# A change to a kernel

A Trainium2 kernel in Tile. Each change is traced through the code before it is run; then its result is given, and at the end why.

## The inputs

From the reference program:

~~~python
D_MODEL = 1024
BATCH = 1
SEQ = 2048
DEPTH = 2
N_A_LAYERS = DEPTH // 2
N_B_LAYERS = DEPTH - N_A_LAYERS
HEAD_DIM = 128
GDN_HEADS = D_MODEL // HEAD_DIM
GDN_DK = HEAD_DIM
GDN_DV = HEAD_DIM
GDN_WIDTH = GDN_HEADS * HEAD_DIM
CONV_K = 4
CHUNK = 64
FOX_HEADS = D_MODEL // HEAD_DIM
FOX_WIDTH = FOX_HEADS * HEAD_DIM
Q_BLOCK = 128
EPS = 1e-6
kernel_name = "yoco_gdn_fox_hybrid"
_drawn_inputs = setup_inputs
def setup_inputs(seed: int = 0) -> dict:
    key = jax.random.key(seed)
    ks = jax.random.split(key, 24)
    D, W, H = D_MODEL, GDN_WIDTH, GDN_HEADS
    nA, nB = N_A_LAYERS, N_B_LAYERS
    def nrm(k, shape, fan_in):
        return jax.random.normal(k, shape, jnp.float32) * (fan_in ** -0.5)
    def gain(k, shape):
        return 1.0 + 0.05 * jax.random.normal(k, shape, jnp.float32)
    dt = jnp.exp(jax.random.uniform(ks[5], (nA, H), jnp.float32, math.log(1e-3), math.log(1e-1)))
    return {
        "x": jax.random.normal(ks[0], (BATCH, SEQ, D), jnp.float32),
        "gdn_pre_norm": gain(ks[1], (nA, D)),
        "gdn_w_in": nrm(ks[2], (nA, D, 4 * W + 2 * H), D),
        "gdn_conv_w": nrm(ks[3], (nA, CONV_K, 3 * W), CONV_K),
        "gdn_a_log": jnp.log(jax.random.uniform(ks[4], (nA, H), jnp.float32, 1.0, 16.0)),
        "gdn_dt_bias": dt + jnp.log(-jnp.expm1(-dt)),
        "gdn_o_norm": gain(ks[6], (nA, GDN_DV)),
        "gdn_w_out": nrm(ks[7], (nA, W, D), W),
        "gdn_post_norm": gain(ks[8], (nA, D)),
        "kv_norm": gain(ks[9], (D,)),
        "kv_w": nrm(ks[10], (D, 2 * FOX_WIDTH + FOX_HEADS), D),
        "kv_forget_bias": 1.0 + 0.5 * jax.random.normal(ks[11], (FOX_HEADS,), jnp.float32),
        "kv_k_norm": gain(ks[12], (HEAD_DIM,)),
        "fox_pre_norm": gain(ks[13], (nB, D)),
        "fox_w_in": nrm(ks[14], (nB, D, 2 * FOX_WIDTH), D),
        "fox_q_norm": gain(ks[15], (nB, HEAD_DIM)),
        "fox_w_out": nrm(ks[16], (nB, FOX_WIDTH, D), FOX_WIDTH),
        "fox_post_norm": gain(ks[17], (nB, D)),
    }
def setup_inputs(seed=0):
    import zlib
    import numpy as np
    out = dict(_drawn_inputs(seed))
    spreads = {}
    factors = {'kv_k_norm': 3.379, 'fox_q_norm': 3.12}
    for name, (base, spread) in spreads.items():
        noise = np.random.default_rng([zlib.crc32(name.encode()), seed]).standard_normal(out[name].shape)
        drawn = base * np.exp(spread * noise) if base else spread * noise
        out[name] = __import__('jax').numpy.asarray(drawn.astype(out[name].dtype))
    for name, factor in factors.items():
        out[name] = (out[name] * factor).astype(out[name].dtype)
    return out
~~~

## The kernel

This version passes the check below. Parts that the changes do not touch are left out, as marked.

~~~python
import math
from contextlib import ExitStack
import concourse.bass as bass
import concourse.tile as tile
from concourse import mybir
from concourse.masks import make_identity
from concourse._compat import with_exitstack
F32 = mybir.dt.float32
F32R = mybir.dt.float32r
BF16 = mybir.dt.bfloat16
I32 = mybir.dt.int32
AF = mybir.ActivationFunctionType
ALU = mybir.AluOpType
PSUM = bass.MemoryType.PSUM
DRAM = bass.MemoryType.DRAM
P = 128
L = 2048
D = 1024
H = 8
KT = D // P
EPS = 1e-6
# ... lines 22 to 26 left out
C_KVN = 105
C_FPN = 113
C_KN = 121
C_QN = 122
def f(ap):
    return ap.bitcast(F32)
class K:
    pass
def setup(k, ins):
    nc, cp = k.nc, k.cp
    k.ident = cp.tile([P, P], F32, name="ident")
# ... lines 38 to 44 left out
    sb0 = sp.enter_context(k.tc.tile_pool(name="sb0", bufs=1, side="left"))
# ... lines 46 to 52 left out
    rows = sb0.tile([P, P], F32, name="rows")
# ... lines 54 to 61 left out
    k.cols = cp.tile([P, P], F32, name="cols")
    with k.tc.tile_pool(name="ps0", bufs=1, space=PSUM) as pp:
        pt = pp.tile([P, P], F32, name="pt0")
# ... lines 65 to 69 left out
    k.qns = cp.tile([P, 1], F32, name="qns")
    nc.vector.tensor_scalar(out=k.qns, in0=k.cols[:, C_QN:C_QN + 1], scalar1=SCALE, scalar2=None, op0=ALU.mult)
def softplus(k, pool, t, shape, nm):
    nc = k.nc
    def tl(s):
        return pool.tile(shape, F32, tag="sp_" + s, name=f"sp_{s}_{nm}")
    a = tl("a")
    nc.vector.scalar_tensor_tensor(out=a, in0=t, scalar=-1.0, in1=t, op0=ALU.mult, op1=ALU.max)
    e = tl("e")
    nc.scalar.activation(e, a, AF.Exp, scale=-1.0)
    u = tl("u")
    nc.vector.tensor_scalar(out=u, in0=e, scalar1=1.0, scalar2=None, op0=ALU.add)
    lnu = tl("l")
    nc.scalar.activation(lnu, u, AF.Ln)
    d = tl("d")
    nc.vector.tensor_scalar(out=d, in0=u, scalar1=1.0, scalar2=None, op0=ALU.subtract)
    z = tl("z")
    nc.vector.tensor_scalar(out=z, in0=d, scalar1=0.0, scalar2=None, op0=ALU.is_equal)
    nc.vector.tensor_tensor(out=d, in0=d, in1=z, op=ALU.add)
    r = tl("r")
    nc.vector.reciprocal(r, d)
    nc.vector.tensor_tensor(out=r, in0=r, in1=lnu, op=ALU.mult)
    nc.vector.tensor_tensor(out=r, in0=r, in1=z, op=ALU.add)
    nc.vector.tensor_tensor(out=r, in0=r, in1=e, op=ALU.mult)
    sp = tl("o")
    nc.vector.scalar_tensor_tensor(out=sp, in0=t, scalar=0.0, in1=r, op0=ALU.max, op1=ALU.add)
    return sp
def rsqrt(k, out, x, n):
    k.nc.gpsimd.tensor_tensor(out=out, in0=x, in1=k.mhalf[:, :n], op=ALU.pow)
def split(k, hi, lo, src, eng=None):
    i = k.nc.scalar.copy(hi, src)
    (eng or k.nc.vector).tensor_tensor(out=lo, in0=src, in1=f(hi), op=ALU.subtract)
    return i.ins
def mm3(nc, out, ah, al, bh, bl, start, stop):
# ... lines 104 to 110 stand in the diff
    U = G * CH
    def pool(st, name, bufs, side, **kw):
        return st.enter_context(tc.tile_pool(name=name, bufs=bufs, side=side, **kw))
    c1 = pool(chain, "gc1", 1, "left")
    c2 = pool(chain, "gc2", 2, "left")
    ps = pool(chain, "gcs", 2, "left", space=PSUM)
    pd = pool(chain, "gcd", 2, "left", space=DRAM)
    p1 = pool(proj_, "gp1", 1, "right")
    p2 = pool(proj_, "gp2", 2, "right")
    pm = pool(proj_, "gpm", 2, "right", space=PSUM)
    pq = pool(proj_, "gpq", 2, "right", space=PSUM)
    w_in = ins["gdn_w_in"][0]
    x = ins["x"][0]
    wab = p1.tile([P, KT, P], F32R, name="wab")
    wab_f = p1.tile([P, KT, 16], F32, name="wab_f")
    wz = p1.tile([P, P], F32, name="wab_z")
    nc.gpsimd.memset(wz, 0.0)
    nc.gpsimd.tensor_copy(wab, wz.unsqueeze(1).to_broadcast([P, KT, P]))
    nc.sync.dma_start(wab_f, w_in[:, 4 * D:4 * D + 16].rearrange("(t p) c -> p t c", p=P))
    nc.scalar.copy(wab[:, :, 0:16], wab_f)
    nc.vector.tensor_tensor(out=wab[:, :, 16:32], in0=wab_f, in1=f(wab[:, :, 0:16]), op=ALU.subtract)
    dtb = p1.tile([P, H], F32, name="dtb")
    nc.sync.dma_start(dtb, ins["gdn_dt_bias"].to_broadcast([P, H]))
    alog = p1.tile([P, H], F32, name="alog")
    nc.sync.dma_start(alog, ins["gdn_a_log"].to_broadcast([P, H]))
    negA = p1.tile([P, H], F32, name="negA")
    nc.scalar.activation(negA, alog, AF.Exp)
    nc.vector.tensor_scalar(out=negA, in0=negA, scalar1=-1.0, scalar2=None, op0=ALU.mult)
    halo = p1.tile([P, 24, 3], F32, name="halo")
    nc.gpsimd.memset(halo, 0.0)
    S = c1.tile([P, H, P], F32, name="S")
    nc.gpsimd.memset(S, 0.0)
    Tn = c1.tile([P, U, 64], F32, name="Tn")
    nc.gpsimd.memset(Tn, 0.0)
    NB = 4 * U
    NG = P // NB
    NS = 32 // NG
    unit = c1.tile([P, NS, 32], F32, name="unit")
    nc.gpsimd.memset(unit, 0.0)
    for cg in range(NG):
        un = unit[cg * NB:(cg + 1) * NB]
        nc.gpsimd.affine_select(out=un, in_=un, pattern=[[-NG, NS], [1, 32]], compare_op=ALU.not_equal,
# ... lines 153 to 158 stand in the diff
        nc.sync.dma_start(w_d[ct, 0], f(wh))
        nc.sync.dma_start(w_d[ct, 1], f(wl))
    def bc(ap, n):
        return ap.unsqueeze(1).to_broadcast([ap.shape[0], n, ap.shape[-1]])
    def prep(qt):
        t0 = qt * TB
        q_ = f"q{qt}"
        xts = []
        xss = p2.tile([P, 4], F32, tag="xss", name=f"xss_{q_}")
        for tt in range(4):
            xt = p2.tile([P, D], F32, tag="x", bufs=4, name=f"x_{q_}_{tt}")
            with tc.high_priority() if qt == 0 else ExitStack():
                nc.sync.dma_start(xt, x[t0 + tt * P:t0 + (tt + 1) * P, :])
            junk = p1.tile([P, D], BF16, tag="junk", name=f"jx_{q_}_{tt}")
            nc.scalar.activation(junk, xt, AF.Square, accum_out=xss[:, tt:tt + 1])
            xts.append(xt)
        if qt == 0:
            for ct, pool_, tag, shape in ((H, c1, "Ai", [P, 32, 32]), (0, c2, "attn", [P, U, P])):
                wr = pool_.tile(shape, F32, tag=tag, name=f"wr0_{ct}").rearrange("p a b -> p (a b)")
                first[ct] = wr = wr.rearrange("p (t c) -> p t c", c=P)
                nc.sync.dma_start(wr, w_in[:, ct * P:(ct + 1) * P].rearrange("(t p) c -> p t c", p=P))
        xrs = p2.tile([P, 4], F32, tag="xrs", name=f"xrs_{q_}")
        step = 1 if qt == 0 else 4
        for tt in range(0, 4, step):
            some = slice(tt, tt + step)
            nc.vector.tensor_scalar(out=xss[:, some], in0=xss[:, some], scalar1=1.0 / D, scalar2=EPS, op0=ALU.mult,
                                    op1=ALU.add)
            rsqrt(k, xrs[:, some], xss[:, some], step)
        for tt in range(4):
# ... lines 188 to 190 left out
        def turn(kt):
            pt = pm.tile([P, TB], F32, tag="tr", name=f"ptx_{q_}_{kt}")
            for tt in range(4):
                nc.tensor.transpose(out=pt[:, tt * P:(tt + 1) * P], in_=xts[tt][:, kt * P:(kt + 1) * P],
                                    identity=k.ident)
            g = k.cols[:, C_PRE + kt:C_PRE + kt + 1]
            nc.scalar.activation(xh[kt], pt, AF.Copy, scale=g)
            nc.vector.scalar_tensor_tensor(out=xl[kt], in0=pt, scalar=g, in1=f(xh[kt]),
                                           op0=ALU.mult, op1=ALU.subtract)
        def decay():
# ... lines 201 to 222 left out
            gh = p2.tile([P, CH, H], F32R, tag="gh", name=f"gh_{q_}")
            nc.vector.tensor_copy(gh, g)
            gl = p2.tile([P, CH, H], F32R, tag="gl", name=f"gl_{q_}")
            nc.vector.tensor_tensor(out=gl, in0=g, in1=f(gh), op=ALU.subtract)
            pg = pq.tile([P, 2, CH * H], F32, tag="kkq", name=f"pg_{q_}")
# ... lines 228 to 238 left out
            return beta, gh, gl, eg, neg
        if qt > 0:
            for kt in range(KT):
                turn(kt)
            return [xh, xl, *decay()]
        state = [xh, xl]
        turns.extend((lambda kt=kt: turn(kt)) for kt in range(KT))
        turns.append(lambda: state.extend(decay()))
        return state
    def project(qt, hg, state, tiles):
        xh, xl = state[:2]
        q_ = f"q{qt}"
        gn = f"{q_}g{hg}"
        kqs, vRs, kds, late = [], [], [], []
        At = c2.tile([P, U, P], F32, tag="At", name=f"At_{gn}")
        attn = c2.tile([P, U, P], F32, tag="attn", name=f"attn_{gn}")
        zT = c2.tile([P, G, TB], F32, tag="zT", name=f"zT_{gn}")
        rq = c2.tile([P, U], F32, tag="rq", name=f"rq_{gn}")
        brk2 = c2.tile([P, U], F32, tag="brk2", name=f"brk2_{gn}")
        def wsplit(col, nm):
            ct = col // P
            wh = p2.tile([P, KT, P], F32R, tag="wh", bufs=4, name=f"wh_{nm}")
            wl = p2.tile([P, KT, P], F32R, tag="wl", bufs=4, name=f"wl_{nm}")
# ... lines 262 to 267 stand in the diff
            else:
                wr = p2.tile([P, D], F32, tag="x", bufs=4, name=f"wr_{nm}").rearrange("p (t c) -> p t c", c=P)
                nc.sync.dma_start(wr, w_in[:, col:col + P].rearrange("(t p) c -> p t c", p=P))
            nc.scalar.copy(wh, wr)
            for i in range(0, KT, 2):
                nc.gpsimd.tensor_tensor(out=wl[:, i:i + 2], in0=wr[:, i:i + 2], in1=f(wh[:, i:i + 2]), op=ALU.subtract)
            kept.append((ct, wh, wl))
            if len(kept) > 2:
                keep()
            return wh, wl
        def proj(col, nm):
            wh, wl = wsplit(col, nm)
            pp = pm.tile([P, TB], F32, tag="mm", name=f"pp_{nm}")
            if turns:
                turns.pop(0)()
            for kt in range(KT):
                if len(turns) > 1:
                    turns.pop(0)()
                mm3(nc, pp, wh[:, kt, :], wl[:, kt, :], xh[kt], xl[kt], kt == 0, kt == KT - 1)
                if kt == 6 and len(pend) > 1:
                    pend.pop(0)()
                yield
            if turns:
                turns.pop(0)()
            return pp
        def decays(h, E):
            rg = p1.tile([P, 2, CH, P], F32R, tag="rg", name=f"rg_{q_}_{h}")
# ... lines 295 to 304 left out
        for hl in range(G):
            h = hg * G + hl
            us = slice(hl * CH, (hl + 1) * CH)
            kq = c2.tile([P, CH, 2, P], F32, tag="kq", bufs=4, name=f"kq_{q_}_{h}")
# ... lines 309 to 339 left out
                    th = p2.tile([P, TB], F32, tag="th", bufs=3, name=f"th_{nm}")
# ... lines 341 to 349 left out
                        pt = pm.tile([P, CH, P], F32, tag="tr", name=f"pt_{nm}")
# ... lines 351 to 354 left out
                                junk = p2.tile([P, P], BF16, tag="junk2", name=f"j_{nm}_{c}")
# ... lines 356 to 388 left out
        for hl in range(G):
# ... lines 390 to 393 left out
            th = p2.tile([P, TB], F32, tag="th", bufs=3, name=f"thz_{q_}_{h}")
# ... lines 395 to 428 left out
        px = ps.tile([P, U, 32], F32, tag="sc", name=f"px_{gn}")
# ... lines 430 to 438 left out
        py = ps.tile([P, U, 32], F32, tag="sc", name=f"py_{gn}")
# ... lines 440 to 480 left out
                R = c2.tile([P, P], F32, tag="R", bufs=3, name=f"R_{un}")
# ... lines 482 to 513 left out
            s1 = c1.tile([P, U], F32, tag="s1", name=f"s1_{gn}")
# ... lines 515 to 517 left out
            s2 = c1.tile([P, U], F32, tag="s2", name=f"s2_{gn}")
            rsqrt(k, s2, s1, U)
            nc.vector.tensor_tensor(out=s2, in0=s2, in1=rq, op=ALU.mult)
        for hl in range(G):
# ... lines 522 to 535 left out
    pend = []
    state = prep(0)
    sides = []
# ... lines 539 to 554 left out
H_LAG = 3
def weave(main, sides, to_end=False):
# ... lines 557 to 569 left out
class Wout:
    def __init__(self, k, nm, oT_d, st, side, raw=None):
        self.k, self.nm, self.oT = k, nm, oT_d
        self.p2 = st.enter_context(k.tc.tile_pool(name=nm + "2", bufs=2, side=side))
        self.raw = raw or (lambda name: self.p2.tile([P, D], F32, tag="wr", bufs=3, name=name))
        self.two = []
    def open2(self, st, side):
        tc, nm = self.k.tc, self.nm
        self.p1 = st.enter_context(tc.tile_pool(name=nm + "1", bufs=1, side=side))
        self.py = st.enter_context(tc.tile_pool(name=nm + "y", bufs=2, side=side))
        self.pm = st.enter_context(tc.tile_pool(name=nm + "m", bufs=4, side=side, space=PSUM))
    def weights(self, w, post, ahead=()):
        k, nm, p1 = self.k, self.nm, self.p1
        nc = k.nc
        self.wh, self.wl = [t[0] for t in ahead], [t[1] for t in ahead]
        for kt in range(len(ahead), KT):
# ... lines 586 to 597 left out
        k, p2, nc = self.k, self.p2, self.k.nc
# ... lines 599 to 605 left out
    def run(self, res, out, rstd=None):
        k, nm, py, wh, wl, pb = self.k, self.nm, self.py, self.wh, self.wl, self.pb
        nc = k.nc
        def sums(tt):
            return [self.pm.tile([P, 512], F32, tag="mm", name=f"pp{nm}_{tt}_{hf}") for hf in range(2)]
# ... lines 611 to 613 left out
        def finish(tt, pps):
            n = f"{nm}_{tt}"
            rows = slice(tt * P, (tt + 1) * P)
            xr = py.tile([P, D], F32, tag="xr", name="xr" + n)
            nc.sync.dma_start(xr, res[rows, :])
            ss = py.tile([P, 2], F32, tag="ss", name="ss" + n)
            y = py.tile([P, D], F32, tag="y", name="y" + n)
            for hf in range(2):
                cs = slice(hf * 512, hf * 512 + 512)
                nc.scalar.activation(y[:, cs], pps[hf], AF.Square, accum_out=ss[:, hf:hf + 1])
            s1 = py.tile([P, 1], F32, tag="s1", name="s1" + n)
            nc.vector.tensor_tensor(out=s1, in0=ss[:, 0:1], in1=ss[:, 1:2], op=ALU.add)
            nc.vector.tensor_scalar(out=s1, in0=s1, scalar1=1.0 / D, scalar2=EPS, op0=ALU.mult, op1=ALU.add)
            rs = py.tile([P, 1], F32, tag="rs", name="rs" + n)
            rsqrt(k, rs, s1, 1)
            for hf in range(2):
                cs = slice(hf * 512, hf * 512 + 512)
                nc.vector.scalar_tensor_tensor(out=y[:, cs], in0=pps[hf], scalar=rs, in1=pb[:, cs],
                                               op0=ALU.mult, op1=ALU.mult)
                add = nc.gpsimd if tt < L // P - 1 or rstd is not None else nc.vector
                add.tensor_tensor(out=y[:, cs], in0=y[:, cs], in1=xr[:, cs], op=ALU.add)
                nc.sync.dma_start(out[rows, cs], y[:, cs])
            if rstd is not None:
                for hf in range(2):
                    nc.scalar.activation(xr[:, hf * 512:hf * 512 + 512], y[:, hf * 512:hf * 512 + 512], AF.Square,
                                         accum_out=ss[:, hf:hf + 1])
                nc.vector.tensor_tensor(out=s1, in0=ss[:, 0:1], in1=ss[:, 1:2], op=ALU.add)
                nc.vector.tensor_scalar(out=s1, in0=s1, scalar1=1.0 / D, scalar2=EPS, op0=ALU.mult, op1=ALU.add)
                rsqrt(k, rstd[:, tt:tt + 1], s1, 1)
        early = 5
        two = [(self.two[tt], sums(tt)) for tt in range(2)]
        for kt in range(early):
            for t in two:
                for hf in range(2):
                    product(t, kt, hf)
                    yield
        for tt in range(L // P):
            t = two[tt] if tt < 2 else (self.load(tt), sums(tt))
            for hf in range(2):
                for kt in range(early if tt < 2 else 0, KT):
                    product(t, kt, hf)
                    yield
            if tt > 0:
# ... lines 657 to 820 stand in the diff
        self.k = k
        self.pa = st.enter_context(k.tc.tile_pool(name="aa", bufs=2, side="right"))
    def run(self, dram, oT_d, stl, str_, w_out, then):
        k, pa = self.k, self.pa
        kT_d, qT_d, v_d, z_d, c_d = dram
        nc, tc = k.nc, k.tc
        NT = L // P
        p1 = stl.enter_context(tc.tile_pool(name="a1", bufs=1, side="left"))
        p2 = stl.enter_context(tc.tile_pool(name="a2", bufs=2, side="left"))
        pv = str_.enter_context(tc.tile_pool(name="a3", bufs=2, side="right"))
        pp_o = str_.enter_context(tc.tile_pool(name="ao", bufs=2, side="right", space=PSUM))
        pp_t = str_.enter_context(tc.tile_pool(name="at", bufs=3, side="right", space=PSUM))
        pp_s = str_.enter_context(tc.tile_pool(name="as", bufs=3, side="right", space=PSUM))
        self.ahead = []
        self.raw = lambda name: p2.tile([P, 2, D], F32, tag="cd", name=name)[:, 0]
        def ahead():
            def half(pool, tag, w, bufs=None):
                nn[0] += 1
                kw = {"bufs": bufs} if bufs else {}
                return pool.tile([P, w], F32R, tag=tag, name=f"wa{nn[0]}", **kw)[:, 0:512]
            nn = [0]
            for kt in range(KT):
                if kt % 2 == 0:
                    wr = p2.tile([P, 2, D], F32, tag="cd", name=f"wra{kt}")
                    nc.sync.dma_start(wr, w_out[kt * P:(kt + 2) * P, :].rearrange("(t p) c -> p t c", p=P))
# ... lines 846 to 976 left out
                    nm = p2.tile([P, 1], F32, tag="nm", name="nm" + n2)
# ... lines 978 to 989 left out
            pt = pp_t.tile([P, 512], F32, tag="pt", name=f"pt{n}")
# ... lines 991 to 993 left out
            ph = pv.tile([P, 512], F32R, tag="ph", bufs=A_AHEAD + 2, name=f"ph{n}")
# ... lines 995 to 1028 left out
        for i, (h, g, j) in enumerate(steps):
# ... lines 1030 to 1043 left out
            if i > len(steps) - A_LEAD and (i - len(steps) + A_LEAD) % 2 == 1:
                next(out_w, None)
# ... lines 1046 to 1050 left out
            ph, pl, cs = ws[i]
            vh, vl = vals[h, j // 4]
            vs = slice(j % 4 * P, j % 4 * P + P)
            mm3(nc, po[:, cs], vh[:, vs], vl[:, vs], ph[:, cs], pl[:, cs], j == 0, j == 4 * g + 3)
            if j == 4 * g + 3:
                ot = pv.tile([P, 512], F32, tag="ot", name=f"ot{h}_{g}")
                nc.vector.tensor_tensor(out=ot, in0=po, in1=gT, op=ALU.mult)
                nc.sync.dma_start(oT_d[h, :, g * 512:g * 512 + 512], ot)
A_LEAD = 22
A_KV = {"k": 5, "v": 6}
A_AHEAD = 3
@with_exitstack
def tile_yoco(ctx, tc, *args):
    ins = dict(zip(_INS, args[:-1]))
    out = args[-1]
    k = K()
    k.nc, k.tc = tc.nc, tc
    k.cp = ctx.enter_context(tc.tile_pool(name="const", bufs=1, side="left"))
    dp = ctx.enter_context(tc.tile_pool(name="dram", bufs=1, space=DRAM))
# ... lines 1070 to 1075 stand in the diff
    chain, proj_, wo, sa, ar, sb, al, ar2, wf, wf2 = (ExitStack() for _ in range(10))
    w1 = []
# ... lines 1078 to 1111 stand in the diff
            w2.append(Wout(k, "wf", o2, wf, "left", at.raw))
        w2[0].two.append(w2[0].load(len(w2[0].two)))
    at.run(dram, o2, al, ar2, ins["fox_w_out"][0], load_w2)
    w2 = w2[0]
    ar2.close()
    w2.open2(wf2, "right")
    w2.weights(ins["fox_w_out"][0], ins["fox_post_norm"], at.ahead)
    for _ in w2.run(h_d, out[0]):
        pass
    wf2.close()
    ar.close()
    wf.close()
    al.close()
_INS = ["x", "gdn_pre_norm", "gdn_w_in", "gdn_conv_w", "gdn_a_log", "gdn_dt_bias", "gdn_o_norm", "gdn_w_out",
        "gdn_post_norm", "kv_norm", "kv_w", "kv_forget_bias", "kv_k_norm", "fox_pre_norm", "fox_w_in", "fox_q_norm",
        "fox_w_out", "fox_post_norm"]
_OUTS = [((1, L, D), "float32")]
def kernel(**inputs):
# ... lines 1130 to 1136 left out
    for name in _INS:
        a = _np.ascontiguousarray(inputs[name])
        arrays[f"in_{name}_dram"] = a
        args.append(nc.dram_tensor(f"in_{name}_dram", a.shape, _mybir.dt.from_np(a.dtype), kind="ExternalInput").ap())
    for i, (shape, dtype) in enumerate(_OUTS):
        dt = _mybir.dt.from_np(_np.dtype(dtype))
        args.append(nc.dram_tensor(f"out_{i}_dram", shape, dt, kind="ExternalOutput").ap())
# ... lines 1144 to 1147 left out
~~~

## The check

Each version is built for the chip and then run in the instruction-level simulator with its race detector on. The run must end, and the outputs must be finite and agree with the reference within bounds. A version can fail by a data race, a semaphore race, a deadlock, NaN or inf, wrong values, a read of memory that it has not written, or a refusal by the build. The simulator fills memory that was never written with NaN and refuses most reads of bytes that still belong to an earlier tile. Tile gives a tile its slot at its first write; tiles of one tag take their slots in the order in which the code first writes them, while other ready work may be reordered; a deadlock over slots is found when the kernel is built.

## Change 1, to the kernel above

~~~diff
--- before.py
+++ after.py
@@ -104,7 +104,7 @@
     nc.tensor.matmul(out, ah, bh, start=start, stop=False)
     nc.tensor.matmul(out, ah, bl, start=False, stop=False)
     nc.tensor.matmul(out, al, bh, start=False, stop=stop)
-def gdn(k, ins, oT_d, chain, proj_, after_proj):
+def gdn(k, ins, oT_d, chain, proj_, after_proj, wg_d):
     nc, tc = k.nc, k.tc
     NQ, TB, CH = 4, 512, 4
     G = 2
@@ -153,6 +153,19 @@
                                 fill=1.0, base=-cg, channel_multiplier=0)
     w_d = pool(chain, "gwd", 1, "left", space=DRAM).tile([32, 2, P, KT, P], F32, name="w_d")
     kept = []
+    gained = [(i, kt) for i in range(4) for kt in range(KT)]
+    count = [0]
+    def gain():
+        count[0] += 1
+        if count[0] % 3 or not gained:
+            return
+        i, kt = gained.pop(0)
+        wn, base, col = (("kv_w", 0, C_KVN), ("fox_w_in", 0, C_FPN), ("kv_w", D, C_KVN), ("fox_w_in", D, C_FPN))[i]
+        w = ins[wn] if wn == "kv_w" else ins[wn][0]
+        wr = p2.tile([P, D], F32, tag="x", bufs=4, name=f"wgr{i}_{kt}")
+        nc.sync.dma_start(wr, w[kt * P:(kt + 1) * P, base:base + D])
+        nc.scalar.activation(wr, wr, AF.Copy, scale=k.cols[:, col + kt:col + kt + 1])
+        nc.sync.dma_start(wg_d[i, kt], wr)
     turns, first = [], {}
     def keep():
         ct, wh, wl = kept.pop(0)
@@ -262,6 +275,7 @@
             if qt > 0:
                 nc.sync.dma_start(f(wh), w_d[ct, 0])
                 nc.sync.dma_start(f(wl), w_d[ct, 1])
+                gain()
                 return wh, wl
             if ct in first:
                 wr = first.pop(ct)
@@ -657,164 +671,304 @@
                 finish(*last)
             last = (tt, t[1])
         finish(*last)
-FORGET = 11
+PRODUCTS = ("P1", "P6", "P7", "P5", "P2", "P4", "P3")
 class Shared:
-    def __init__(self, k, ins, dram, st):
+    KINDS = ("k", "q", "v", "z")
+    BLOCKS = (((0, 0), (1, 1)), ((2, 2), (3, 0), (4, 1)), ((5, 2), (6, 0), (7, 1)))
+    def __init__(self, k, ins, dram, wg_d, st):
         tc = k.tc
-        self.k, self.ins = k, ins
+        self.k, self.ins, self.wg = k, ins, wg_d
         self.kT, self.qT, self.v, self.z, self.c = dram
+        self.a1 = st.enter_context(tc.tile_pool(name="sA", bufs=1, side="left"))
         self.p1 = st.enter_context(tc.tile_pool(name="s1", bufs=1, side="left"))
         self.p2 = st.enter_context(tc.tile_pool(name="s2", bufs=2, side="left"))
         self.ph = st.enter_context(tc.tile_pool(name="sh", bufs=2, side="left", space=PSUM))
-        self.hT = {}
+        self.rows = {}
+        self.quads = {}
     def open2(self, st):
         tc = self.k.tc
-        self.q1 = st.enter_context(tc.tile_pool(name="t1", bufs=1, side="right"))
-        self.q2 = st.enter_context(tc.tile_pool(name="t2", bufs=2, side="right"))
-        self.pm = st.enter_context(tc.tile_pool(name="tm", bufs=2, side="right", space=PSUM))
-        self.pr = st.enter_context(tc.tile_pool(name="tr", bufs=2, side="right", space=PSUM))
-    def hprep(self, tb, h_d):
+        def pool(name, bufs, **kw):
+            return st.enter_context(tc.tile_pool(name=name, bufs=bufs, side="right", **kw))
+        self.rw = pool("tw", 3)
+        self.tt = pool("tt", 1)
+        self.rg = pool("tg", 3)
+        self.a2 = pool("tA", 1)
+        self.q1 = pool("t1", 1)
+        self.q2 = pool("t2", 2)
+        self.py = pool("ty", 3, space=PSUM)
+        self.px = pool("tx", 3, space=PSUM)
+    def prep(self, p, slot, h_d):
         k, p1, p2 = self.k, self.p1, self.p2
         nc = k.nc
-        hh = p2.tile([P, KT, 512], F32R, tag="hh", name=f"hh{tb}")
-        hl = p2.tile([P, KT, 512], F32R, tag="hl", name=f"hl{tb}")
-        for i in range(4):
-            tt = tb * 4 + i
-            ht = p2.tile([P, D], F32, tag="ht", name=f"ht{tt}")
+        q = {}
+        for i in range(2):
+            tt = 2 * p + i
+            ht = p2.tile([P, D], F32, tag="ht", bufs=1, name=f"ht{tt}")
             nc.sync.dma_start(ht, h_d[tt * P:(tt + 1) * P, :])
             nc.vector.tensor_scalar(out=ht, in0=ht, scalar1=k.hrs[:, tt:tt + 1], scalar2=None, op0=ALU.mult)
             for kg in range(2):
-                pt = self.ph.tile([P, 4, P], F32, tag="ht", name=f"pth{tt}_{kg}")
+                pt = self.ph.tile([P, 4, P], F32, tag="tr", name=f"pth{tt}_{kg}")
                 for j in range(4):
                     kt = kg * 4 + j
                     nc.tensor.transpose(out=pt[:, j, :], in_=ht[:, kt * P:(kt + 1) * P], identity=k.ident)
-                dh = hh[:, kg * 4:kg * 4 + 4, i * P:(i + 1) * P]
-                nc.scalar.copy(dh, pt)
-                nc.vector.tensor_tensor(out=hl[:, kg * 4:kg * 4 + 4, i * P:(i + 1) * P], in0=pt, in1=f(dh),
-                                        op=ALU.subtract)
+                q[i, kg] = p2.tile([P, 4, P], F32, tag=f"q{i}{kg}", name=f"q{p}_{i}{kg}")
+                nc.scalar.copy(q[i, kg], pt)
                 yield
-        self.hT[tb] = (hh, hl)
-    KINDS = (("k", "kv_w", 0, C_KVN), ("q", "fox_w_in", 0, C_FPN), ("v", "kv_w", D, C_KVN), ("z", "fox_w_in", D, C_FPN))
-    def wsplit(self, i, half):
+        pool = self.a2 if slot == 2 else self.a1
+        def parts(src, name):
+            hi = pool.tile([P, 4, P], F32R, tag=f"h{name}_{slot}", name=f"h{name}_{p}")
+            lo = pool.tile([P, 4, P], F32R, tag=f"l{name}_{slot}", name=f"l{name}_{p}")
+            split(k, hi, lo, src)
+            self.rows[name, slot] = hi, lo
+        def both(out, a, b, op):
+            nc.gpsimd.tensor_tensor(out=out, in0=a, in1=b, op=op)
+        s1 = p2.tile([P, 4, P], F32, tag="s1", name=f"s1_{p}")
+        both(s1, q[1, 0], q[1, 1], ALU.add)
+        parts(q[0, 0], "P1")
+        yield
+        both(q[1, 0], q[0, 0], q[1, 0], ALU.subtract)
+        both(q[0, 0], s1, q[0, 0], ALU.subtract)
+        parts(q[0, 0], "P6")
+        yield
+        parts(q[1, 0], "P7")
+        yield
+        parts(s1, "P5")
+        yield
+        parts(q[0, 1], "P2")
+        yield
+        parts(q[1, 1], "P4")
+        yield
+        both(q[0, 1], q[0, 1], q[0, 0], ALU.subtract)
+        parts(q[0, 1], "P3")
+        yield
+    def forget_weights(self):
         k = self.k
         nc = k.nc
-        kind, wn, base, gcol = self.KINDS[i // 4]
-        w = self.ins[wn] if wn == "kv_w" else self.ins[wn][0]
-        col = base + (i % 4) * 256
-        nm = f"{kind}{i % 4}_{half}"
-        pool = (self.p1, self.q1)[i % 2] if i else self.p1
-        n = 256 + (H if i == FORGET else 0)
-        wh = pool.tile([P, KT, 256 + H], F32R, tag="wh", name=f"wh_{nm}")[:, :, 0:n]
-        wl = pool.tile([P, KT, 256 + H], F32R, tag="wl", name=f"wl_{nm}")[:, :, 0:n]
+        self.wf = self.q1.tile([P, 12, P], F32R, name="wf")
+        wz = self.q2.tile([P, 2, 512], F32, tag="cc", bufs=4, name="wfz")
+        nc.gpsimd.memset(wz[:, 0, 0:P], 0.0)
+        nc.gpsimd.tensor_copy(self.wf, wz[:, 0, 0:P].unsqueeze(1).to_broadcast([P, 12, P]))
+        wr = wz[:, 1, 0:12 * H].rearrange("p (t h) -> p t h", h=H)
+        nc.sync.dma_start(wr[:, 0:KT], self.ins["kv_w"][:, 2 * D:2 * D + H].rearrange("(t p) c -> p t c", p=P))
+        for kt in range(KT):
+            nc.vector.tensor_scalar(out=wr[:, kt], in0=wr[:, kt], scalar1=k.cols[:, C_KVN + kt:C_KVN + kt + 1],
+                                    scalar2=None, op0=ALU.mult)
+        nc.vector.tensor_tensor(out=wr[:, KT:12], in0=wr[:, 4:KT], in1=wr[:, 0:4], op=ALU.subtract)
+        nc.scalar.copy(self.wf[:, :, 0:H], wr)
+        nc.vector.tensor_tensor(out=self.wf[:, :, H:2 * H], in0=wr, in1=f(self.wf[:, :, 0:H]), op=ALU.subtract)
+        self.t = self.q1.tile([P, L // P, H], F32, name="ft")
+    def forget(self, p, slot):
+        k, q1 = self.k, self.q1
+        nc = k.nc
+        pf = self.ph.tile([P, 4, P], F32, tag="tr", name=f"pf{p}")
+        for i, terms in enumerate(((("P1", 0), ("P2", 4)), (("P5", 0), ("P4", 8)))):
+            for j, (name, w0) in enumerate(terms):
+                for kt in range(4):
+                    for n, part in enumerate(self.rows[name, slot]):
+                        nc.tensor.matmul(pf[:, i], self.wf[:, w0 + kt], part[:, kt], start=i + j + kt + n == 0,
+                                         stop=j + kt + n == 5, skip_group_check=True)
+        fT = q1.tile([32, 2, P], F32, tag="fT", name=f"fT{p}")
+        nc.vector.tensor_copy(fT, pf[0:32, 0:2])
+        yield
+        pf2 = self.ph.tile([P, 4, P], F32, tag="tr", name=f"pg{p}")
+        for i in range(2):
+            nc.tensor.transpose(out=pf2[:, i, 0:32], in_=fT[:, i], identity=k.ident[0:32, 0:32])
+        f2 = q1.tile([P, 2, 2 * H], F32, tag="f2", name=f"f2{p}")
+        nc.vector.tensor_copy(f2, pf2[:, 0:2, 0:2 * H])
+        nc.vector.tensor_tensor(out=self.t[:, 2 * p:2 * p + 2], in0=f2[:, :, 0:H], in1=f2[:, :, H:2 * H], op=ALU.add)
+    def raw(self, g):
+        kind, j = g % 8 // 2, g % 2
         for hf in range(2):
-            wr = self.p1.tile([P, KT // 2, 256 + H], F32, tag="wr", name=f"wr_{nm}_{hf}")[:, :, 0:n]
-            nc.sync.dma_start(wr, w[hf * 512:hf * 512 + 512, col:col + n].rearrange("(t p) c -> p t c", p=P))
-            for j in range(KT // 2):
-                kt = hf * KT // 2 + j
-                g = k.cols[:, gcol + kt:gcol + kt + 1]
-                nc.scalar.activation(wh[:, kt], wr[:, j], AF.Copy, scale=g)
-                nc.vector.scalar_tensor_tensor(out=wl[:, kt], in0=wr[:, j], scalar=g, in1=f(wh[:, kt]),
-                                               op0=ALU.mult, op1=ALU.subtract)
-        return wh, wl
-    def run(self, half, first):
+            w = self.rw.tile([P, 4, 2, 256], F32, tag="w", name=f"w{g}_{hf}")
+            self.k.nc.sync.dma_start(w.rearrange("p t a b -> p t (a b)"),
+                                     self.wg[kind, hf * 4:hf * 4 + 4, :, j * 512:j * 512 + 512].rearrange("t p c -> p t c"))
+            self.quads[g, hf] = w
+    def sums(self, g, i):
+        lo, hi = self.quads[g, 0], self.quads[g, 1]
+        T = self.quads
+        a, b = {1: (lo[:, :, 1], lo[:, :, 0]), 2: (hi[:, :, 1], T.get((g, "T1"))), 3: (hi[:, :, 1], lo[:, :, 1]),
+                4: (hi[:, :, 0], T.get((g, "T2")))}[i]
+        t = T[g, f"T{i}"] = T[g, "T2"] if i == 4 else self.tt.tile([P, 4, 256], F32, tag=f"T{i}", name=f"T{g}_{i}")
+        self.k.nc.gpsimd.tensor_tensor(out=t, in0=a, in1=b, op=ALU.subtract)
+    def columns(self, g, name):
+        src = {"P1": lambda: self.quads[g, 0][:, :, 0], "P2": lambda: self.quads[g, 1][:, :, 0],
+               "P3": lambda: self.quads[g, 1][:, :, 1], "P4": lambda: self.quads[g, "T4"],
+               "P5": lambda: self.quads[g, "T1"], "P6": lambda: self.quads[g, "T2"],
+               "P7": lambda: self.quads[g, "T3"]}[name]()
+        hi = self.rg.tile([P, 4, 256], F32R, tag="gh", name=f"gh{g}_{name}")
+        lo = self.rg.tile([P, 4, 256], F32R, tag="gl", name=f"gl{g}_{name}")
+        split(self.k, hi, lo, src)
+        return hi, lo
+    def run(self, h_d):
         k, q2 = self.k, self.q2
         nc = k.nc
-        last = None
-        if half == 0:
-            self.t = self.q1.tile([P, L // P, H], F32, name="ft")
-        for i in range(16):
-            kind, cp_ = self.KINDS[i // 4][0], i % 4
-            wh, wl = first if i == 0 else self.wsplit(i, half)
-            pts = [None]
-            def project(tp, kind=kind, cp_=cp_, wh=wh, wl=wl, i=i):
-                n = f"{kind}{cp_}_{tp}"
-                hh, hl = self.hT[tp // 2]
-                if i == FORGET:
-                    pp = [self.pr.tile([P, 256 + H], F32, tag=f"tr{j}", name=f"pp{n}_{j}") for j in range(2)]
+        NG = 8 * len(self.BLOCKS)
+        work = [(g, name) for g in range(NG) for name in PRODUCTS]
+        ready = []
+        ahead = 2
+        pend = []
+        def tick():
+            for e in list(pend):
+                e[0] -= 1
+                if e[0] < 0:
+                    pend.remove(e)
+                    e[1]()
+        self.raw(0)
+        for i in (1, 2, 3):
+            self.sums(0, i)
+        for n in range(ahead):
+            ready.append(self.columns(*work[n]))
+        self.forget_weights()
+        later = []
+        for n, (g, name) in enumerate(work):
+            b, gi = g // 8, g % 8
+            pairs = self.BLOCKS[b]
+            pi = n % 7
+            if pi == 0:
+                cc, one, X, Y = {}, {}, {}, {}
+                if g + 1 < NG:
+                    self.raw(g + 1)
+                self.sums(g, 4)
+            if g + 1 < NG and pi in (2, 4, 5):
+                self.sums(g + 1, {2: 1, 4: 2, 5: 3}[pi])
+            if n + ahead < len(work):
+                ready.append(self.columns(*work[n + ahead]))
+            bh, bl = ready.pop(0)
+            for p, slot in pairs:
+                ah, al = self.rows[name, slot]
+                nm = f"{g}_{p}"
+                if name == "P1":
+                    X[p] = self.px.tile([P, 2, 256], F32, tag="X", name=f"X{nm}")
+                    one[p] = self.rg.tile([P, 256], F32, tag="one", name=f"one{nm}")
+                elif name == "P6":
+                    cc[p] = q2.tile([P, 2, 512], F32, tag="cc", bufs=4, name=f"cc{nm}")
+                elif name == "P7":
+                    Y[p] = self.py.tile([P, 2, 256], F32, tag="Y", name=f"Y{nm}")
+                R = X[p][:, int(name == "P6")] if name in ("P1", "P6", "P2") else Y[p][:, int(name in ("P5", "P3"))]
+                first = name in ("P1", "P7")
+                last = name in ("P2", "P6", "P4", "P3")
+                for kt in range(4):
+                    for j, (a, w) in enumerate(((ah, bh), (ah, bl), (al, bh))):
+                        nc.tensor.matmul(R, a[:, kt], w[:, kt], start=first and kt + j == 0,
+                                         stop=last and kt + j == 5, skip_group_check=True)
+                if name != "P1":
+                    c = cc[p]
+                    c11, c12, c21, c22 = (c[:, i, j * 256:j * 256 + 256] for i in range(2) for j in range(2))
+                if name == "P1":
+                    nc.scalar.copy(one[p], R)
+                elif name == "P2":
+                    nc.scalar.copy(c11, R)
                 else:
-                    pp = self.pm.tile([P, 2, 2, P], F32, tag="mm", name="pp" + n)
-                for j in range(2):
-                    ts_ = slice((tp % 2 * 2 + j) * P, (tp % 2 * 2 + j + 1) * P)
-                    dst = pp[j] if i == FORGET else pp[:, j].rearrange("p a b -> p (a b)")
-                    for kt in range(KT):
-                        mm3(nc, dst, hh[:, kt, ts_], hl[:, kt, ts_], wh[:, kt], wl[:, kt], kt == 0, kt == KT - 1)
-                return pp
-            def finish(tp, pp, kind=kind, cp_=cp_, pts=pts, i=i):
-                n = f"{kind}{cp_}_{tp}"
-                if kind in "kq":
-                    ss = q2.tile([P, 4], F32, tag="kss", name="kss" + n)
-                    for i in range(4):
-                        junk = q2.tile([P, P], BF16, tag="junk2", name=f"j{n}_{i}")
-                        nc.scalar.activation(junk, pp[:, i // 2, i % 2], AF.Square, accum_out=ss[:, i:i + 1])
-                    nc.vector.tensor_scalar(out=ss, in0=ss, scalar1=1.0 / P, scalar2=EPS, op0=ALU.mult, op1=ALU.add)
-                    rs = q2.tile([P, 4], F32, tag="krs", name="krs" + n)
-                    rsqrt(k, rs, ss, 4)
-                    kn = q2.tile([P, 4, P], F32, tag="vt", name="kn" + n)
-                    for i in range(4):
-                        nc.vector.tensor_scalar(out=kn[:, i], in0=pp[:, i // 2, i % 2], scalar1=rs[:, i:i + 1],
-                                                scalar2=None, op0=ALU.mult)
-                    if tp % 2 == 0:
-                        pts[0] = [self.pr.tile([P, 512], F32, tag=f"tr{i}", name=f"ptr{n}_{i}") for i in range(2)]
-                    for i in range(4):
-                        o = (tp % 2 * 2 + i // 2) * P
-                        nc.tensor.transpose(out=pts[0][i % 2][:, o:o + P], in_=kn[:, i], identity=k.ident)
-                    if tp % 2 == 1:
-                        for i in range(2):
-                            kt_ = q2.tile([P, 512], F32, tag="kt", name=f"kt{n}_{i}")
-                            gain = k.cols[:, C_KN:C_KN + 1] if kind == "k" else k.qns
-                            nc.scalar.activation(kt_, pts[0][i], AF.Copy, scale=gain)
-                            dst = self.kT if kind == "k" else self.qT
-                            nc.sync.dma_start(dst[cp_ * 2 + i, :, (tp - 1) * 256:(tp + 1) * 256], kt_)
+                    dst, src = {"P6": (c12, one[p]), "P7": (c21, c12), "P5": (c22, c21), "P4": (c21, c12), "P3": (c12, c12)}[name]
+                    nc.vector.tensor_tensor(out=dst, in0=src, in1=R, op=ALU.add)
+                if name == "P3":
+                    self.finish(g, p, c, pend)
+                tick()
+            if b + 1 < len(self.BLOCKS):
+                nxt = self.BLOCKS[b + 1]
+                if b == 0:
+                    if gi == 1 and pi == 0:
+                        later = [self.prep(*nxt[0], h_d)]
+                    if gi == 1:
+                        next(later[0], None)
+                    if gi == 2:
+                        next(later[0], None)
+                    soon = nxt[1:]
                 else:
-                    vt = q2.tile([P, 2, 2 * P], F32, tag="vt", name="vt" + n)
-                    if i != FORGET:
-                        ppf = pp.rearrange("p j a b -> p j (a b)")
-                    if i == FORGET:
-                        for j in range(2):
-                            nc.scalar.copy(vt[:, j], pp[j][:, 0:256])
-                            nc.vector.tensor_copy(self.t[:, tp * 2 + j], pp[j][:, 256:256 + H])
-                    elif kind == "v":
-                        nc.scalar.copy(vt, ppf)
-                    else:
-                        th = q2.tile([P, 2, 2 * P], F32, tag="th", name="th" + n)
-                        nc.scalar.activation(th, ppf, AF.Tanh, scale=0.5)
-                        nc.vector.scalar_tensor_tensor(out=vt, in0=th, scalar=1.0, in1=ppf, op0=ALU.add, op1=ALU.mult)
-                    dst = self.v if kind == "v" else self.z
-                    nc.sync.dma_start(dst[tp * 256:tp * 256 + 256, cp_ * 256:cp_ * 256 + 256]
-                                      .rearrange("(j p) c -> p j c", p=P), vt)
-            for tp in range(half * 4, half * 4 + 4):
-                pp = project(tp)
-                if last is not None:
-                    last[0](*last[1:])
-                    if i == FORGET + 1 and tp == L // P // 2 - 4:
-                        self.gates()
-                last = (finish, tp, pp)
-        last[0](*last[1:])
+                    soon = nxt
+                if gi == 5 and pi == 0:
+                    later = [self.prep(p, s, h_d) for p, s in soon]
+                if gi in (5, 6) and pi < 4:
+                    next(later[gi - 5])
+                if gi == 7:
+                    for x in later[:2]:
+                        next(x, None)
+                    if pi == 6 and len(later) > 2:
+                        for _ in range(4 + 7):
+                            next(later[2])
+            if gi in (1, 3) and pi in (0, 2, 4) and pi // 2 < len(pairs) and gi == 1:
+                fg = self.forget(*pairs[pi // 2])
+                next(fg)
+                pend.append([3, lambda fg=fg: next(fg, None)])
+            if g == NG - 2 and pi == 6:
+                self.gates()
+        while pend:
+            tick()
+    def finish(self, g, p, c, pend):
+        k, q2 = self.k, self.q2
+        nc = k.nc
+        kind, j = self.KINDS[g % 8 // 2], g % 2
+        n = f"{g}_{p}"
+        flat = c.rearrange("p a b -> p (a b)")
+        if kind in "kq":
+            c8 = flat.rearrange("p (a d) -> p a d", d=P)
+            sq = self.q1.tile([P, 8, P], F32, tag="sq", name="sq" + n)
+            nc.scalar.activation(sq, c8, AF.Square)
+            ss = q2.tile([P, 8], F32, tag="kss", name="kss" + n)
+            nc.vector.tensor_reduce(out=ss, in_=sq, axis=mybir.AxisListType.X, op=ALU.add)
+            nc.vector.tensor_scalar(out=ss, in0=ss, scalar1=1.0 / P, scalar2=EPS, op0=ALU.mult, op1=ALU.add)
+            rs = q2.tile([P, 8], F32, tag="krs", name="krs" + n)
+            rsqrt(k, rs, ss, 8)
+            nc.vector.tensor_tensor(out=c8, in0=c8, in1=rs.unsqueeze(2).to_broadcast([P, 8, P]), op=ALU.mult)
+            gain = k.cols[:, C_KN:C_KN + 1] if kind == "k" else k.qns
+            dst = self.kT if kind == "k" else self.qT
+            def turn(hh):
+                pt = self.ph.tile([P, 4, P], F32, tag="tr", name=f"ptr{n}_{hh}")
+                for i in range(4):
+                    h, t = i // 2, i % 2
+                    nc.tensor.transpose(out=pt[:, i], in_=c8[:, 4 * t + 2 * hh + h], identity=k.ident)
+                kt_ = q2.tile([P, 2, 256], F32, tag="kt", name=f"kt{n}_{hh}")
+                nc.scalar.activation(kt_.rearrange("p a b -> p (a b)"), pt.rearrange("p a b -> p (a b)"), AF.Copy,
+                                     scale=gain)
+                h0 = 4 * j + 2 * hh
+                nc.sync.dma_start(dst[h0:h0 + 2, :, p * 256:p * 256 + 256].rearrange("h p t -> p h t"), kt_)
+            pend.append([5, lambda: turn(0)])
+            pend.append([6, lambda: turn(1)])
+            return
+        if kind == "z":
+            th = self.q1.tile([P, 8, P], F32, tag="sq", name="th" + n).rearrange("p a d -> p (a d)")
+            nc.scalar.activation(th, flat, AF.Tanh, scale=0.5)
+            nc.vector.scalar_tensor_tensor(out=flat, in0=th, scalar=1.0, in1=flat, op0=ALU.add, op1=ALU.mult)
+        dst = self.v if kind == "v" else self.z
+        nc.sync.dma_start(dst[p * 256:p * 256 + 256, j * 512:j * 512 + 512].rearrange("(t p) c -> p t c", p=P), c)
     def gates(self):
-        k, p1, t = self.k, self.q1, self.t
+        k, t = self.k, self.t
         nc = k.nc
         NT = L // P
-        fb = p1.tile([P, H], F32, name="fb")
+        class Slices:
+            def __init__(s):
+                s.n = 0
+            def tile(s, shape, dt, tag=None, name=None):
+                if s.n == 0:
+                    s.big = self.rw.tile([P, 4, 2, 256], F32, tag="w", name="small").rearrange("p t a b -> p (t a b)")
+                w = 1
+                for e in shape[1:]:
+                    w *= e
+                ap = s.big[:, s.n * P:s.n * P + w]
+                s.n += (w + P - 1) // P
+                return ap if len(shape) == 2 else ap.rearrange("p (a b) -> p a b", b=shape[2])
+        pool = Slices()
+        fb = self.q1.tile([P, H], F32, name="fb")
         nc.sync.dma_start(fb, self.ins["kv_forget_bias"].rearrange("(a h) -> a h", a=1).to_broadcast([P, H]))
         nc.vector.tensor_tensor(out=t, in0=t, in1=fb.unsqueeze(1).to_broadcast([P, NT, H]), op=ALU.add)
         nc.vector.tensor_scalar(out=t, in0=t, scalar1=-1.0, scalar2=None, op0=ALU.mult)
-        nlf = softplus(k, p1, t, [P, NT, H], "f")
-        pc = self.pr.tile([P, 2, NT * H], F32, tag="tr0", name="pc")
+        nlf = softplus(k, pool, t, [P, NT, H], "f")
+        pc = self.ph.tile([P, 4, P], F32, tag="tr", name="pc")
         nf = nlf.rearrange("p a b -> p (a b)")
         nc.tensor.matmul(pc[:, 0], k.tri, nf, start=True, stop=True)
         nc.tensor.matmul(pc[:, 1], k.ones, nf, start=True, stop=True)
-        cc = p1.tile([P, 2, NT, H], F32, tag="cc", name="cc")
-        nc.vector.tensor_copy(cc.rearrange("p k a b -> p k (a b)"), pc)
-        car = p1.tile([P, NT, H], F32, tag="car", name="car")
+        cc = pool.tile([P, 2 * NT, H], F32).rearrange("p (k a) b -> p k a b", k=2)
+        nc.vector.tensor_copy(cc.rearrange("p k a b -> p k (a b)"), pc[:, 0:2])
+        car = pool.tile([P, NT, H], F32)
         nc.vector.memset(car[:, 0], 0.0)
         for tt in range(1, NT):
             nc.vector.tensor_tensor(out=car[:, tt], in0=car[:, tt - 1], in1=cc[:, 1, tt - 1], op=ALU.add)
-        cn = p1.tile([P, H, NT], F32, tag="cn", name="cn")
+        cn = pool.tile([P, H, NT], F32)
         nc.vector.tensor_tensor(out=cn.rearrange("p h t -> p t h"), in0=car, in1=cc[:, 0], op=ALU.add)
-        pcT = self.pr.tile([P, P], F32, tag="tr1", name="pcT")
-        nc.tensor.transpose(out=pcT, in_=cn.rearrange("p a b -> p (a b)"), identity=k.ident)
-        cT = p1.tile([P, P], F32, tag="cT", name="cT")
-        nc.vector.tensor_copy(cT, pcT)
+        pcT = self.ph.tile([P, 4, P], F32, tag="tr", name="pcT")
+        nc.tensor.transpose(out=pcT[:, 0], in_=cn.rearrange("p a b -> p (a b)"), identity=k.ident)
+        cT = pool.tile([P, P], F32)
+        nc.vector.tensor_copy(cT, pcT[:, 0])
         nc.sync.dma_start(self.c.rearrange("h (t p) -> (h t) p", p=P), cT)
 class Attention:
     def __init__(self, k, st):
@@ -1070,6 +1224,7 @@
     setup(k, ins)
     oT = dp.tile([H, P, L], F32, name="oT_d")
     h_d = dp.tile([L, D], F32, name="h_d")
+    wg_d = dp.tile([4, KT, P, D], F32, name="wg_d")
     dram = (dp.tile([H, P, L], F32, name="kT_d"), dp.tile([H, P, L], F32, name="qT_d"), dp.tile([L, D], F32, name="v_d"),
             dp.tile([L, D], F32, name="z_d"), dp.tile([H, L], F32, name="c_d"))
     o2 = dp.tile([H, P, L], F32, name="o2_d")
@@ -1078,34 +1233,29 @@
     def open_w1():
         w1.append(Wout(k, "wg", oT, wo, "right"))
         w1[0].open2(wo, "right")
-    sides = gdn(k, ins, oT, chain, proj_, open_w1)
+    sides = gdn(k, ins, oT, chain, proj_, open_w1, wg_d)
     w1[0].weights(ins["gdn_w_out"][0], ins["gdn_post_norm"])
     k.hrs = k.cp.tile([P, L // P], F32, name="hrs")
     steps = w1[0].run(ins["x"][0], h_d, k.hrs)
     done = weave(steps, sides)
     chain.close()
-    sh = Shared(k, ins, dram, sa)
-    halves = (x for tb in range(2) for x in sh.hprep(tb, h_d))
-    ready = [2 * KT * (i + H_LAG) + j * KT for i in range(8) for j in range(2)]
+    sh = Shared(k, ins, dram, wg_d, sa)
+    parts = (x for p, slot in sh.BLOCKS[0] for x in sh.prep(p, slot, h_d))
+    ready = [2 * KT * (i + H_LAG) + j * KT for i in range(4) for j in range(2)]
+    ready = ready[0:4] + [ready[3] + 8 + 2 * i for i in range(7)] + ready[4:8] + [ready[7] + 8 + 2 * i for i in range(7)]
     for _ in steps:
         done += 1
         if ready and done >= ready[0]:
             ready.pop(0)
-            next(halves)
-    for _ in halves:
+            next(parts)
+    for _ in parts:
         pass
-    first = sh.wsplit(0, 0)
     wo.close()
-    at = Attention(k, ar)
     sh.open2(sb)
-    sh.run(0, first)
-    first = sh.wsplit(0, 1)
-    for tb in (2, 3):
-        for _ in sh.hprep(tb, h_d):
-            pass
-    sh.run(1, first)
+    sh.run(h_d)
     sb.close()
     sa.close()
+    at = Attention(k, ar)
     w2 = []
     def load_w2(at):
         if not w2:
~~~

### Trace

1. Hunks in order.
 - `gdn` gains a `wg_d` argument.
 - `gain()` is added: on every third call it loads a weight row tile into tag "x" (bufs 4), scales it on ScalarE and stores it to `wg_d[i, kt]`.
 - `wsplit` calls `gain()` for `qt > 0`.
 - `Shared` is rewritten as a 2x2 block product with seven multiplications. Its SBUF pools are sA, s1, s2, tw, tt, tg, tA, t1 and t2. Its PSUM tags are "tr" (2), "X" (3) and "Y" (3).
 - `forget`, `finish` and `gates` are rewritten; `gates` carves its temporaries from one "w" tile.
 - `tile_yoco` allocates `wg_d`, staggers `prep`, and opens `Attention` after `sa.close()`.

2. `gain`: are all 32 tiles of `wg_d` written before `raw` reads them? `w_d` has 32 column tiles and each `proj` calls `wsplit` once. Three quarters with `qt > 0` give 96 calls if every column tile is projected once per quarter, and 96/3 = 32 = 4*KT. The `proj` call sites are left out, but 4 heads-groups x 2 heads x 4 kinds agrees with 32. The kinds (k, q, v, z) match `KINDS`, with base columns 0 or D and the proper norm columns. The load, in-place scale and store share one tile, so Tile orders them.

3. Tag "x" in `gain`: for `qt > 0`, `prep` reads its four `xt` tiles inside its own call (`turn(kt)` runs at once). A `gain` tile therefore only waits for readers written earlier, and no slot cycle forms.

4. Algebra. With A11=q00, A12=q01, A21=q10, A22=q11: s1=A21+A22; q10 becomes S3=A11-A21; q00 becomes S2=s1-A11 after P1 was split; q01 becomes S4=A12-S2. On the weights, T1=B12-B11, T2=B22-T1, T3=B22-B12, T4=B21-T2.
 - X[0]=P1, copied to `one`; X[1]=P6; c12=P1+P6.
 - Y[0]=P7, c21=c12+P7. Y[1]=P5, c22=c21+P5. X[0] then holds P1+P2, which is c11.
 - P4 accumulates on P7, so c21=c12+P7+P4. P3 accumulates on P5, so c12=c12+P5+P3.
 These are the right four blocks; since T4 has the opposite sign to the usual form, adding P4 is right.

5. Written bits. `start` is set only at P1's first matmul (bank X) and P7's first matmul (bank Y). The Trainium skill's PSUM page says the first flagged matmul clears the bits of the whole 2 KiB bank for its quadrants, and an unflagged one overwrites where a bit is clear and adds where it is set. So P6 in X[1] and P5 in Y[1] overwrite first and then add; P2, P4 and P3 add. The other half is never restarted mid-group. Reads by ScalarE or VectorE between products lie in the same tile as the next TensorE write, and Tile serialises same-bank pairs. X and Y are each [P,2,256] F32, one bank per tile: 3+3+2 = 8 banks.

6. Weight slots, tag "w" bufs 3: lo0, hi0, lo1, and then hi1 takes lo0's slot. Readers of lo0 are sums 1 and 3 and the P1 columns, all issued before `raw(1)`. At `raw(2)`, lo2 takes hi0 (last read by the P3 columns of group 0 at pi=4) and hi2 takes lo1 (last read by the P1 columns of group 1, issued at group 0, pi=5). The "small" tile at g=22, pi=6 follows hi23 and takes hi22's slot, last read at pi=4.

7. T tiles, one buffer each. The P5 columns read T1 at pi=1, and the next T1 is written at pi=2. T2 is overwritten as T4 at pi=0: was P6's split earlier? It is issued at the previous group's pi=6, or in the pre-loop for g=0. The P4 columns read T4 at pi=3; the next T2 is written at pi=4. T3 is read at pi=0 and rewritten at pi=5. For "gh"/"gl" with bufs 3, iteration n holds columns n, n+1, n+2. All orders agree.

8. Row slots. Does `prep` overwrite a row another pair still needs? `prep` yields 4+7 times. In block 0, pair 2 uses the free slot 2 and takes 7 steps at gi=1 and the rest at gi=2. Pairs 3 and 4 take four q steps at gi=5 and gi=6; at gi=7, step pi writes the product just consumed, because `parts` follows the order of `PRODUCTS` and comes after the pair loop. In block 1, pairs 5 and 6 do likewise, and pair 7 runs whole at pi=6, after P3's last read of slot 1. Its q tiles take slots of pair 5, whose last `parts` came just before. `forget` reads rows only at gi=1.

9. Tag "cc", bufs 4, three pairs. Pair 0's `turn(1)` has delay 6, so it fires on the seventh tick: three in P3, three in P1, then P6 of pair 0. The fourth slot serves P6 of pair 0; P6 of pair 1 then needs pair 0's old slot, already read in code order. Pair 1's turn fires at P6 of pair 1, before pair 2 writes. With two pairs four slots suffice outright. The `wfz` tile only shifts the rotation.

10. `forget`: tile 0 is A11·W1+A12·W2; tile 1 is S1·W1+A22·(W2-W1), with `wr[:, 8:12]` formed so. `wf` is zeroed before columns 0:16 are filled, so rows 0:32 of `pf` are written. The second half fires on the fourth tick, before the next `forget` writes the single-buffer `fT`. Eight pairs fill `ft` by g=17, and `gates` runs at g=22.

11. `gates`: eight softplus slices, two for cc, and one each for car, cn and cT make 13 of 16. `finish`: c8 index 4t+2hh+h goes to `pt[:, 2h+t]`, matching `kt_` [h, 256 tokens] and `dst`. `rsqrt` width 8 equals U, used already. GpSimd operands are all SBUF; VectorE takes one PSUM input.

12. SBUF bytes per partition.
 - Left: sA 2x7x2x2048 = 57344; s2 4096+16384+4096 = 24576. Sum 81920.
 - Right: tw 24576; tt 12288; tg 12288+12288+3072 = 27648; tA 28672; t1 6144+512+1024+128+4096+32 = 11936; t2 16384+64+64+4096 = 20608. Sum 125728.
 - Together 207648 against about 212,800, leaving about 5,200. Known constants ident, cols, tri, ones take 2048, and hrs, qns about 96, leaving about 3,000. The other constants are in lines left out, so the total cannot be closed exactly.

13. `prep` staging: `finish(tt)` issues `h_d` at about 16(tt+2) steps, while `ready` begins tile i at 16(i+3) or later; `run` reads tiles 4 and up after `steps` ended. Pool closing is nested on each side: wo before open2, sb before sa, then `Attention`.

14. Weighing. No fault is found. The riskiest new access is the shared-bank accumulation, closed by `first = name in ("P1", "P7")`, with row reuse next, closed by the matching `PRODUCTS` order. What remains is the tight SBUF total and some rounding growth from the seven-product form, which split operands should hold small. The forecast is that the version passes.

Verdict before the run: it passes the check (chance of passing: 83 in 100).

### Result

The version passed the check. It also gave the right result on a Trainium2 chip.

## Why change 1 passed

A near version deadlocked:

~~~text
DeadlockException: Deadlock detected!
Tile ht8_17369 (needed by I-17370, InstDMACopy from kernel.py::707) is waiting for a slot of tag 'ht' of pool 's2' (bufs=1); all of that tag's slots are held by ht6_17359.
Tile T9_1_18028 (needed by I-18029, InstTensorTensor from kernel.py::792) is waiting for a slot of tag 'T1' of pool 'tt' (bufs=1); all of that tag's slots are held by T8_1_17720.
Tile w10_0_18276 (needed by I-18277, InstDMACopy from kernel.py::783) is waiting for a slot of tag 'w' of pool 'tw' (bufs=3); all of that tag's slots are held by w8_1_17627, w9_0_17928, w9_1_17930.
[cut]
~~~

From that version to this one:

~~~diff
--- before.py
+++ after.py
@@ -860,5 +860,5 @@
                     nc.scalar.copy(c11, R)
                 else:
-                    dst, src = {"P6": (c12, one[p]), "P7": (c21, c12), "P5": (c22, c21), "P4": (c21, c21), "P3": (c12, c12)}[name]
+                    dst, src = {"P6": (c12, one[p]), "P7": (c21, c12), "P5": (c22, c21), "P4": (c21, c12), "P3": (c12, c12)}[name]
                     nc.vector.tensor_tensor(out=dst, in0=src, in1=R, op=ALU.add)
                 if name == "P3":
@@ -877,9 +877,8 @@
                 else:
                     soon = nxt
-                if gi == 6 and pi == 0:
+                if gi == 5 and pi == 0:
                     later = [self.prep(p, s, h_d) for p, s in soon]
-                if gi == 6 and pi < 4:
-                    for x in later[:2]:
-                        next(x, None)
+                if gi in (5, 6) and pi < 4:
+                    next(later[gi - 5])
                 if gi == 7:
                     for x in later[:2]:
~~~

The weak place is `ht`, now a `bufs=1` tag. Each `ht` tile is read by the transposes of two steps (`kg` 0 and 1), with a `yield` between.

The near version ran `for x in later[:2]: next(x, None)` at `gi == 6`. Pair 3 loaded `ht6` and took `kg` 0. Pair 4 then wrote `ht8`, before pair 3's `kg` 1 had read `ht6`. The message names that pair: `ht8_17369` waits for the one slot, held by `ht6_17359`. The return edge is likely tag "tr": `pth8_0` stands before `pth6_1` in the code and needs `ht8`, while `ht6` is freed only after `pth6_1`. The waits of `T9_1` and `w10_0` are likely downstream; the report is cut.

`next(later[gi - 5])` with `gi in (5, 6) and pi < 4` gives pair 3 all four yields before pair 4 starts. Later preparations do the same, and pair 7 runs whole at `pi == 6`.

The rule, that one slot is handed on in code order after its last reader, comes from the check's text and the message.

The first hunk matters too. `Y[p][:, 0]` already holds P7+P4, so `(c21, c21)` would add P7 twice; `(c21, c12)` does not. Not run: the near version did not build.

The trace in hindsight. The forecast was right. The recounts agree: 32 gain tiles, 8 banks, 13 of 16 slices, 207648 bytes, and the seventh tick for `turn(1)`.

Step 4 decided the values and closes the P4 source: "c21=c12+P7+P4". Step 8 printed the deciding order, "Pairs 3 and 4 take four q steps at gi=5 and gi=6", but used it for row slots. The one-slot `ht` tag, the nearest deadlock, was not tested against that order, so the reasons are incomplete.

Step 2 rested on left-out `proj` calls, step 12 on left-out constants. The pass settles the space doubt, and the right result on the chip supports the rounding guess of step 14.

To carry over. When generators that share a `bufs=1` tag are interleaved, list which tile is still unread at each `yield`, and check that no other generator first writes that tag before its last reader stands in the code.
